# A change to a kernel

A Trainium2 kernel in raw Bass. Each change is traced through the code before it is run; then its result is given, and at the end why.

## The inputs

From the reference program:

~~~python
D_MODEL = 1024
BATCH = 1
SEQ = 256
DEPTH = 2
N_MIXERS = 2
N_MOBA = (DEPTH + 1) // 2
N_GDN = DEPTH // 2
MOBA_HEAD_DIM = 128
MOBA_HEADS = D_MODEL // MOBA_HEAD_DIM
MOBA_WIDTH = MOBA_HEADS * MOBA_HEAD_DIM
MOBA_BLOCK = 256
MOBA_TOP_K = 3
MOBA_Q_CHUNK = 64
MOBA_IN = 4 * MOBA_WIDTH
GDN_HEAD_DIM = 128
GDN_HEADS = D_MODEL // GDN_HEAD_DIM
GDN_WIDTH = GDN_HEADS * GDN_HEAD_DIM
GDN_CONV = 4
GDN_CHUNK = 64
GDN_IN = 4 * GDN_WIDTH + 2 * GDN_HEADS
DEEPNORM_ALPHA = (2.0 * DEPTH) ** 0.25
DEEPNORM_BETA = (8.0 * DEPTH) ** -0.25
LN_EPS = 1e-5
RMS_EPS = 1e-6
L2_EPS = 1e-6
ADA_INIT_SCALE = 0.1
NEG = -1e30
DEPTH_2 = 1
F32 = jnp.float32
EPS = 1e-6
MEM_LEN = 256
GRID_W = 64
CONV_W = 3
ML_HEADS = 4
ML_HEAD_DIM = 128
ML_WIDTH = ML_HEADS * ML_HEAD_DIM
ML_CHUNK = 64
NA_HEADS = 8
NA_HEAD_DIM = 64
NA_WIDTH = NA_HEADS * NA_HEAD_DIM
NA_WIN_ROWS_MAX = 8
NA_WIN_COLS = 16
XA_HEADS = 4
XA_HEAD_DIM = 128
XA_WIDTH = XA_HEADS * XA_HEAD_DIM
N_BRANCHES = 3
D_FF = 2816
def setup_inputs(seed=0):
    out = dict(first_inputs(seed))
    for name, value in second_inputs(seed + 1).items():
        if name != "x":
            out[name + "_2"] = value
    return out
def setup_inputs(seed=0):
    import zlib
    import numpy as np
    out = dict(_drawn_inputs(seed))
    spreads = {}
    factors = {'ln_g': 3.083,
     'gdn_norm_w': 25.836,
     'b_ml_igate_2': 64.0,
     'b_ml_conv_2': 21.582,
     'ml_norm_g_2': 19.131,
     'na_rpb_2': 28.637,
     'mem_norm_g_2': 8.0,
     'b_merge_gate_2': 8.0,
     'b_ffn_conv_2': 20.674,
     'ln_b': 4.091,
     'ffn_norm_g_2': 5.72}
    for name, (base, spread) in spreads.items():
        noise = np.random.default_rng([zlib.crc32(name.encode()), seed]).standard_normal(out[name].shape)
        drawn = base * np.exp(spread * noise) if base else spread * noise
        out[name] = __import__('jax').numpy.asarray(drawn.astype(out[name].dtype))
    for name, factor in factors.items():
        out[name] = (out[name] * factor).astype(out[name].dtype)
    return out
~~~

## The kernel

This version passes the check below. Parts that the changes do not touch are left out, as marked.

~~~python
from contextlib import ExitStack
import numpy as np
import concourse.bass as bass
from concourse import mybir
F32 = mybir.dt.float32
F32R = mybir.dt.float32r
ALU = mybir.AluOpType
ACT = mybir.ActivationFunctionType
X = mybir.AxisListType.X
P = 128
D = 1024
KT = D // P
S = 256
NEG = -1e30
DEPTH = 2
ALPHA = (2.0 * DEPTH) ** 0.25
LN_EPS = 1e-5
EPS = 1e-6
FF = 2816
FT = FF // P
UNIT = 8
GROUP = 4
PAIR = 2
RAW = 4
ADA = 48
LEVELS = 7
STAGES = [("moba_in", 32), ("moba_out", 8), ("gdn_in", 32), ("gdn_out", 8),
          ("mem_kv", 8), ("w_in", 32), ("merge", 24), ("branch", 12), ("w_out", 8), ("ffn_up", 44),
          ("ffn_down", 24)]
FIRST = {}
_n = 0
for _name, _count in STAGES:
    FIRST[_name] = _n
    _n += _count
UNITS = _n
LOADED = {n: 16 + f + (32 if f else 0) for n, f in FIRST.items()}
STRIDE = {n: 8 if n == "moba_in" else 4 for n in FIRST}
COUNT = dict(STAGES)
# ... lines 39 to 42 left out
PCOL = {}
# ... lines 44 to 49 left out
CCOL = {}
# ... lines 51 to 59 left out
        _program(nc, io, ctx)
def _program(nc, io, ctx):
# ... lines 62 to 71 stand in the diff
        ("_exp",): [("moba", 16), ("na", 16), ("xa", 8)],
        ("_high",): [("na", 8), ("xa", 4)],
        ("_turned", "_natural"): [("moba_v", 4), ("mem_v", 2), ("ml_v", 2), ("na_v", 2)],
        ("_hi", "_lo"): [(f"in{n}", KT) for n in range(6)] + [("in6m", 4), ("in7", KT), ("in8", KT), ("in9", FT)],
# ... lines 76 to 84 left out
    def sem(name):
        name = shared.get(name, name)
        if name not in sems:
            sems[name] = ctx.enter_context(nc.semaphore(name))
        return sems[name]
    def after(name, n):
        return sem(name), n + start.get(name, 0)
    raw = sb("raw", [P, RAW, PAIR * UNIT * P])
    w_hi = sb("w_hi", [P, GROUP, UNIT * P], F32R)
    w_lo = sb("w_lo", [P, GROUP, UNIT * P], F32R)
    in_hi = sb("in_hi", [P, FT, S], F32R)
    in_lo = sb("in_lo", [P, FT, S], F32R)
    x_t = sb("x_t", [P, KT, S])
    proj = sb("proj", [P, 32, S])
    params = sb("params", [P, NPARAM])
    consts = sb("consts", [P, NCONST])
    gdn_wg = sb("gdn_wg", [P, KT, 16])
    ml_wg = sb("ml_wg", [P, KT, 2 * ML_ROWS])
# ... lines 103 to 108 stand in the diff
    mcol = sb("mcol", [P, 2, 2, ML_ROWS])
    small = sb("small", [P, 2, 16])
    work = sb("work", [P, 5 * 1024])
    memkv = sb("memkv", [P, 8, S])
    mem_vnat = sb("mem_vnat", [P, 2, 4 * P])
    ps = ctx.enter_context(nc.psum_tensor("ps", [P, 8, 512], F32))
# ... lines 115 to 118 left out
    sq = area(0, KT, S)
    h_t = area(2048, KT, S)
# ... lines 121 to 124 left out
    bias = [area(4096, 2, S), area(4608, 2, S)]
# ... lines 126 to 140 left out
    ones = consts[:, CCOL["fw"]:CCOL["fw"] + P]
    def param(name, k=0, n=1, rows_=P):
        return params[0:rows_, PCOL[name] + k:PCOL[name] + k + n]
# ... lines 144 to 146 left out
    def half(bank, k):
        return ps[:, bank, k * S:(k + 1) * S]
    def flat(t):
        return t.rearrange("p a b -> p (a b)")
    loaded, hi_done, lo_done, unit_done, taken = (sem(n) for n in
        ("pair_loaded", "unit_hi", "unit_lo", "unit_multiplied", "bank_taken"))
    def all_taken(name, n=None):
        return GROUP + FIRST[name] + (COUNT[name] if n is None else n)
    block = ctx.enter_context(nc.Block())
    @block.sync
    def _(sp):
        sp.dma_start(params[:], io["params"]).then_inc(sem("params_in"), 16)
        sp.dma_start(consts[:], io["consts"]).then_inc(sem("consts_in"), 16)
        sp.dma_start(x_t[:], io["x_t"]).then_inc(sem("x_in"), 16)
        sp.dma_start(gdn_wg[:], io["gdn_wg"]).then_inc(sem("gate_w_in"), 16)
        sp.dma_start(ml_wg[:], io["ml_wg"]).then_inc(sem("gate_w_in"), 16)
        def load(g, src, i=None):
# ... lines 164 to 181 left out
        with sp.Fori(0, 8) as i:
            for c in range(RAW):
                src, first = (io["moba_in"], c) if c < 2 else (io["ada"], 6 + c)
                load(8 + c, src[bass.ds(i * 2 + first, 1)].rearrange("a p n -> (a p) n"), i)
        for name, units in STAGES[1:]:
# ... lines 187 to 190 left out
            done = head + (pairs - head) // RAW * RAW
# ... lines 192 to 195 left out
        sp.wait_ge(*after("final_done", KT))
        sp.dma_start(io["out"], proj[:, 0:KT, :]).then_inc(sem("out_stored"), 16)
# ... lines 198 to 215 stand in the diff
                for m, (b, k) in enumerate(blocks):
# ... lines 217 to 219 left out
        def sum_tiles(out, src, ready, name, tiles=KT):
            for k in range(tiles):
                pe.wait_ge(*after(ready, k + 1))
                mm = pe.matmul(out, ones, src[:, k, :], start=(k == 0), stop=(k == tiles - 1))
            mm.then_inc(sem(name), 1)
        def transposes(src, tiles, banks, name, per_bank=2):
            for t in range(tiles):
                bank = banks[(t // 2) % len(banks)]
# ... lines 228 to 263 left out
        def add_partitions(chunks, name):
            for c in range(chunks):
                for n in range(KT):
                    mm = pe.matmul(ps[:, 7, c * KT + n:c * KT + n + 1], acc[:, c, n * P:(n + 1) * P], ones[:, 0:1],
                                   start=True, stop=True)
            mm.then_inc(sem(name), 1)
# ... lines 270 to 277 stand in the diff
        transposes(proj[:, 16:24, :], 8, (4, 5, 6), "moba_v")
        pe.wait_ge(*after("moba_v_natural", 4))
# ... lines 280 to 299 stand in the diff
                mm = pe.transpose(ps[:, 6, (2 * n + c) * 8:(2 * n + c) * 8 + 8], rows[0:8, r, c * P:(c + 1) * P],
                                  ident[0:8, 0:8])
        mm.then_inc(sem("gdn_cols"), 1)
        for t in range(16):
# ... lines 304 to 306 left out
            pe.matmul(half(t % 4, 0), ones, gsq[:, t % 4, :], start=True, stop=True).then_inc(sem("gdn_sum"), 1)
# ... lines 308 to 346 left out
                        mm.then_inc(sem("gdn_p"), 1)
# ... lines 348 to 351 left out
                    mm.then_inc(sem("gdn_p"), 1)
# ... lines 353 to 398 left out
        for h in range(8):
            pe.wait_ge(*after("gdn_osq", h + 1))
# ... lines 401 to 414 stand in the diff
                               start=(k == 0), stop=(k == KT - 1))
# ... lines 416 to 422 stand in the diff
        for n in range(2):
# ... lines 424 to 457 left out
        for h in range(4):
            pe.wait_ge(*after("ml_hsq", h + 1))
            pe.matmul(half(h, 0), ones, gsq[:, h, :], start=True, stop=True).then_inc(sem("ml_hsum"), 1)
# ... lines 461 to 466 left out
        pe.wait_ge(*after("na_out", 8))
# ... lines 468 to 474 stand in the diff
        first = FIRST["branch"]
        for i in range(3):
            for u in range(GROUP):
                n = first + GROUP * i + u
                pe.wait_ge(lo_done, LOADED["branch"] + GROUP * i + u + 1)
                pe.wait_ge(taken, n + 1)
# ... lines 481 to 492 stand in the diff
                pe.wait_ge(lo_done, i * 12 + (LOADED["ffn_down"] + u + 1))
# ... lines 494 to 501 stand in the diff
        def link(ins):
            act_in[0] += 1
            ins.then_inc(sem("act_chain"), 1)
            act.wait_ge(*after("act_chain", act_in[0]))
        def high_part(r, u, i=None, stride=0):
            c = slice((r % PAIR) * UNIT * P, (r % PAIR + 1) * UNIT * P)
            if i is None:
                act.wait_ge(loaded, r // PAIR + 1)
                src = raw[:, (r // PAIR) % RAW, c]
            else:
                act.wait_ge(loaded, i * (stride // PAIR) + (r // PAIR + 1))
                slot = (i * (stride // PAIR) + r // PAIR) % RAW
                src = raw[:, bass.ds(slot, 1), c].rearrange("p a b -> p (a b)")
            act.copy(w_hi[:, u, :], src).then_inc(hi_done, 1)
        def high(name, n):
            if FIRST[name] + n >= GROUP:
                act.wait_ge(unit_done, FIRST[name] + n - GROUP + 1)
            high_part(LOADED[name] + n, n % GROUP)
        def project(name, evac, first_group=0, groups=None):
            first = FIRST[name]
            groups = COUNT[name] // GROUP if groups is None else groups
            with act.Fori(first_group, first_group + groups) as i:
                for u in range(GROUP):
                    act.wait_ge(unit_done, i * GROUP + (first + u + 1))
                    evac(i, u)
                    high_part(LOADED[name] + STRIDE[name] + u, u, i, STRIDE[name])
        def plain(dst):
            def evac(i, u):
                act.copy(dst[:, bass.ds(i * GROUP + u, 1), :], ps[:, u:u + 1, 0:S]).then_inc(taken, 1)
            return evac
        def split(tag, tiles, src, ready, ready_at, base=0):
# ... lines 533 to 543 stand in the diff
                           ).then_inc(sem(f"{tag}_root"), 1)
        def eps_col(eps):
            return small[:, 1, 15:16] if eps == LN_EPS else small[:, 1, 14:15]
        def gdn_root(act, t):
            act.wait_ge(*after("gdn_sum", t + 1))
# ... lines 549 to 558 stand in the diff
        act.wait_ge(*after("params_in", 16))
        act.activation(cs[:], param("c", 0, 8), ACT.Silu).then_inc(sem("cs_ready"), 1)
        act.wait_ge(*after("cs_ready", 1))
        for n in range(GROUP):
            high("moba_in", n)
# ... lines 564 to 571 left out
        def attention(name, heads, finish):
            for h in range(heads + 1):
                if h < heads:
                    act.wait_ge(*after(f"{name}_max", h + 1))
                    for qt in range(2):
                        act.activation(lg[h % 2][:, qt, :], lg[h % 2][:, qt, :], ACT.Exp,
                                       bias=small[:, 0, 4 * (h % 2) + qt:4 * (h % 2) + qt + 1],
# ... lines 579 to 582 left out
                if h < heads:
# ... lines 584 to 586 left out
                    act.copy(flat(pt), ps[:, 6, :]).then_inc(sem(f"{name}_pt"), 1)
        act.wait_ge(taken, all_taken("moba_in"))
        act.activation(proj[:, 24:32, :], proj[:, 24:32, :], ACT.Silu).then_inc(sem("moba_z"), 1)
        natural("moba_v", 8, (4, 5, 6), vnat)
        def moba_finish(h):
# ... lines 592 to 612 stand in the diff
        act.wait_ge(*after("gdn_z", 1))
        link(act.activation(rows[0:8, 1, :], rows[0:8, 0, :], ACT.Abs))
        link(act.activation(rows[0:8, 1, :], rows[0:8, 1, :], ACT.Exp, scale=-1.0))
        act.activation(rows[0:8, 1, :], rows[0:8, 1, :], ACT.Ln, bias=1.0).then_inc(sem("gdn_ln"), 1)
        def evac_conv(i, u):
            act.wait_ge(*after("conv_free", i * GROUP + (u + 1)))
# ... lines 619 to 624 stand in the diff
        act.wait_ge(*after("conv_free", GROUP + 24))
# ... lines 626 to 629 left out
        act.copy(gcol[:].rearrange("p a b c -> p (a b c)"), ps[:, 6, 0:32]).then_inc(sem("gdn_col_done"), 1)
        for t in range(16):
# ... lines 632 to 634 left out
            act.activation(gsq[:, t % 4, :], proj[:, t, :], ACT.Square).then_inc(sem("gdn_sq"), 1)
# ... lines 636 to 641 left out
        for sg in range(2):
# ... lines 643 to 666 left out
            act.copy(flat(u0), ps[:, 6, :]).then_inc(sem("gdn_u0s"), 1)
            act.wait_ge(*after("gdn_w", sg + 1))
            act.mul(flat(wn), ps[:, 7, :], -1.0).then_inc(sem("gdn_ws"), 1)
            for q in range(2):
                act.wait_ge(*after("gdn_ot", 2 * sg + q + 1))
                act.copy(flat(proj[:, 4 * sg + 2 * q:4 * sg + 2 * q + 2, :]), ps[:, 2 + q, :]).then_inc(sem("gdn_o"), 1)
        for h in range(8):
# ... lines 674 to 676 left out
            act.activation(gsq[:, h % 4, :], proj[:, h, :], ACT.Square).then_inc(sem("gdn_osq"), 1)
            if h >= 3:
# ... lines 679 to 697 stand in the diff
        link(act.activation(rows[:, 2, :], rows[:, 2, :], ACT.Exp, scale=-1.0))
        act.activation(rows[:, 2, :], rows[:, 2, :], ACT.Ln, bias=1.0).then_inc(sem("ml_ln"), 1)
        project("w_in", plain(proj))
        act.wait_ge(taken, all_taken("w_in"))
# ... lines 702 to 727 left out
        def high_of(name, base, h, rows_):
# ... lines 729 to 731 left out
            act.copy(in_hi[p0:p0 + rows_, base + t, :], ps[p0:p0 + rows_, 7, 0:S]).then_inc(sem(f"{name}_high"), 1)
# ... lines 733 to 735 left out
        def evac_gate(i, u):
            act.activation(proj[:, bass.ds(i * GROUP + u, 1), :], ps[:, u:u + 1, 0:S], ACT.Sigmoid,
                           bias=params[:, bass.ds(i * GROUP + (PCOL["merge_b"] + u), 1)]).then_inc(taken, 1)
        act.wait_ge(*after("in6m_lo", 4))
        project("merge", evac_gate)
        act.wait_ge(taken, all_taken("merge"))
# ... lines 742 to 749 stand in the diff
        with act.Fori(0, COUNT["ffn_up"] // GROUP) as i:
            for m in range(2):
                act.wait_ge(unit_done, i * GROUP + (first + 2 * m + 1))
                act.wait_ge(*after("ffn_pair_free", i * 2 + (m + 1)))
                act.copy(cin[m][:, 1:1 + S], ps[:, 2 * m, 0:S]).then_inc(taken, 1)
                act.wait_ge(unit_done, i * GROUP + (first + 2 * m + 2))
                act.copy(fbuf[m][:, 1, :], ps[:, 2 * m + 1, 0:S]).then_inc(taken, 1)
                for u in (2 * m, 2 * m + 1):
                    high_part(LOADED["ffn_up"] + GROUP + u, u, i, GROUP)
# ... lines 759 to 773 stand in the diff
        count = [0]
        def link(ins):
            count[0] += 1
            ins.then_inc(sem("dve_chain"), 1)
            dve.wait_ge(*after("dve_chain", count[0]))
# ... lines 779 to 786 left out
        def low(name, n):
            dve.wait_ge(hi_done, FIRST[name] + n + 1)
            low_part(unit_at(LOADED[name] + n), n % GROUP)
# ... lines 790 to 792 left out
        def project(name, before=None, first_group=0, groups=None):
            groups = COUNT[name] // GROUP if groups is None else groups
            with dve.Fori(first_group, first_group + groups) as i:
                for u in range(GROUP):
                    if before:
                        before(i, u)
                    low_in_loop(name, i, u)
        def split(tag, tiles, src, base=0):
            for k in range(tiles):
                dve.wait_ge(*after(f"{tag}_hi", k + 1))
                dve.tensor_tensor(in_lo[:, base + k, :], src(k), in_hi[:, base + k, :].bitcast(F32), ALU.subtract
                                  ).then_inc(sem(f"{tag}_lo"), 1)
        def h_tile(k):
            return h_t[:, k, :]
# ... lines 807 to 825 left out
        def modulation(at, chunks, name):
# ... lines 827 to 830 left out
            scale = flat_mod[:, one_plus:one_plus + KT]
            link(dve.tensor_scalar(scale, scale, 1.0, None, ALU.add))
        modulation(0, 2, "mod_first")
        dve.wait_ge(*after("x_in", 16))
        for k in range(KT):
# ... lines 836 to 842 stand in the diff
                r = LOADED["moba_in"] + GROUP + u
                dve.wait_ge(loaded, i * (8 // PAIR) + (r // PAIR + 1))
                dve.wait_ge(lo_done, i * 8 + r)
                a = acc[:, bass.ds(i // 2, 1), :].rearrange("p a b -> p (a b)")
                dve.scalar_tensor_tensor(a, unit_at(r, i, 8), cs[:, bass.ds((i % 2) * GROUP + u, 1)], a,
                                         ALU.mult, ALU.add).then_inc(lo_done, 1)
            for u in range(GROUP):
# ... lines 850 to 855 stand in the diff
                    dve.wait_ge(*after(f"{name}_scores", h + 1))
# ... lines 857 to 865 left out
                    for qt in range(2):
                        ins = dve.tensor_scalar(lg[h % 2][:, qt, :], lg[h % 2][:, qt, :], a[:, qt:qt + 1], None, ALU.mult)
# ... lines 868 to 876 left out
        def moba_logits(h):
            for qt in range(2):
                ins = dve.scalar_tensor_tensor(lg[h % 2][:, qt, :], half(4 + h % 2, qt), float(P) ** -0.5,
                                               strip("neg", qt), ALU.mult, ALU.add)
            ins.then_inc(sem("moba_logits"), 1)
        def moba_finish(h):
# ... lines 883 to 885 left out
            dve.tensor_tensor(gated[h % 2], half(7, 0), proj[:, 24 + h, :], ALU.mult).then_inc(sem("moba_out"), 1)
            dve.wait_ge(*after("in1_hi", h + 1))
            dve.tensor_tensor(in_lo[:, h, :], gated[h % 2], in_hi[:, h, :].bitcast(F32), ALU.subtract
# ... lines 889 to 920 stand in the diff
        dve.tensor_scalar(rows[0:8, 0, :], ps[0:8, 6, 0:S], param("dt_bias", 0, 1, 8), None, ALU.add
                          ).then_inc(sem("gdn_z"), 1)
        dve.wait_ge(*after("gdn_ln", 1))
        link(dve.scalar_tensor_tensor(rows[0:8, 0, :], rows[0:8, 0, :], 0.0, rows[0:8, 1, :], ALU.max, ALU.add))
        dve.wait_ge(*after("gdn_a", 1))
        link(dve.tensor_scalar(rows[0:8, 0, :], rows[0:8, 0, :], gexp[0:8, 2, 0:1], -1.0, ALU.mult, ALU.mult))
        for c in range(2):
            ins = dve.tensor_tensor_scan(rows[0:8, 2, c * P:(c + 1) * P], rows[0:8, 4, c * P:(c + 1) * P],
                                         rows[0:8, 0, c * P:(c + 1) * P], 0.0, ALU.add, ALU.add)
        ins.then_inc(sem("gdn_rows"), 1)
        def conv(i, u):
            first = FIRST["gdn_in"]
# ... lines 933 to 999 left out
        for h in range(8):
            dve.wait_ge(*after("gdn_rms", h + 1))
            link(dve.reciprocal(rb[:, h % 4, :], rb[:, h % 4, :]))
# ... lines 1003 to 1016 stand in the diff
        dve.tensor_scalar(rows[:, 1, :], ps[0:ML_ROWS, 7, 0:S], param("b_fg", 0, 1, ML_ROWS), None, ALU.add
                          ).then_inc(sem("ml_pre"), 1)
        dve.wait_ge(*after("ml_ln", 1))
        link(dve.scalar_tensor_tensor(rows[:, 1, :], rows[:, 1, :], 0.0, rows[:, 2, :], ALU.min, ALU.subtract))
# ... lines 1021 to 1090 left out
        first = FIRST["branch"]
        for n in range(COUNT["branch"]):
# ... lines 1093 to 1095 left out
            gate = proj[:, 8 * b + 2 * u:8 * b + 2 * u + 2, :]
            dst = h_t[:, 2 * u:2 * u + 2, :]
            if b == 0:
                ins = dve.tensor_tensor(dst, gate, out, ALU.mult)
            else:
                ins = dve.tensor_tensor(gate, gate, out, ALU.mult)
            ins.then_inc(taken, 1)
            if b:
                dve.wait_ge(taken, all_taken("branch", n + 1))
                ins = dve.tensor_tensor(dst, dst, gate, ALU.add).then_inc(sem("merged"), 1)
            else:
# ... lines 1107 to 1118 stand in the diff
            dve.memset(cin[m][:, 1 + S:2 + S], 0.0).then_inc(sem("edges"), 1)
        dve.wait_ge(*after("edges", GROUP + 4))
        dve.sem_inc(sem("ffn_pair_free"), 2)
        first = FIRST["ffn_up"]
        with dve.Fori(0, COUNT["ffn_up"] // GROUP) as i:
            for m in range(2):
                dve.wait_ge(taken, i * GROUP + (GROUP + first + 2 * m + 1))
# ... lines 1126 to 1133 left out
                for u in (2 * m, 2 * m + 1):
                    low_in_loop("ffn_up", i, u)
                dve.wait_ge(*after("ffn_gelu", i * 2 + (m + 1)))
                dve.wait_ge(taken, i * GROUP + (GROUP + first + 2 * m + 2))
                dve.tensor_tensor(proj[:, bass.ds(i * 2 + m, 1), :], fbuf[m][:, 0:1, :], fbuf[m][:, 1:2, :], ALU.mult
# ... lines 1139 to 1155 stand in the diff
                g = 2 * sg + p
                for m in range(2):
                    pool.wait_ge(*after("gdn_qe", 2 * g + m + 1))
                    ins = pool.tensor_tensor(qg[:, 2 * p + m, :], qg[:, 2 * p + m, :], proj[:, 2 * g + m, P:S], ALU.mult)
                ins.then_inc(sem("gdn_qg"), 1)
            for lv in range(LEVELS):
                for p in range(2):
# ... lines 1163 to 1169 left out
                    else:
                        pool.wait_ge(*after("gdn_p", n - 1))
# ... lines 1172 to 1174 left out
                    if lv == 0:
                        pool.wait_ge(*after("gdn_a0", g + 1))
# ... lines 1177 to 1184 stand in the diff
                for qt in range(2):
                    pool.tensor_tensor(eb[:, 2 * d + qt, :], eb[:, 2 * d + qt, :], strip(name, qt), ALU.mult
                                       ).then_inc(sem("ml_masked"), 1)
        pool.wait_ge(*after("ml_hsum", 4))
        for h in range(8):
            if h >= 2:
                pool.wait_ge(*after("na_logits", h - 1))
            pool.dma_start(bias[h % 2], io["na_bias"][h]).then_inc(sem("na_bias_in"), 16)
# ... lines 1193 to 1198 stand in the diff
    out = {
# ... lines 1200 to 1227 left out
def kernel(**inputs):
# ... lines 1229 to 1232 left out
    w_in = t["w_in_2"][0]
# ... lines 1234 to 1252 left out
    a["x_t"] = _tiles(t["x"][0])
# ... lines 1254 to 1278 left out
    io = {n: nc.dram_tensor(f"in_{n}", v.shape, F32, kind="ExternalInput").ap() for n, v in a.items()}
    io["out"] = nc.dram_tensor("out_t", (P, KT, S), F32, kind="ExternalOutput").ap()
# ... lines 1281 to 1284 left out
~~~

## The check

Each version is built for the chip and then run in the instruction-level simulator with its race detector on. The run must end, and the outputs must be finite and agree with the reference within bounds. A version can fail by a data race, a semaphore race, a deadlock, NaN or inf, wrong values, a read of memory that it has not written, or a refusal by the build. The simulator fills memory that was never written with NaN and refuses most reads of bytes that still belong to an earlier tile. The race detector takes semaphore waits and drains, with what follows from them, as order. Queue order serves between TensorE's matmuls and transposes, except in the row-tile case below; on another engine it does not order a compute instruction's write after an earlier compute instruction's read, whatever the distance. It also counts as data races, when nothing orders them, two engines on one PSUM bank and 32-partition quadrant, reads included; two matmuls from different row tiles of one tiling mode into one bank and quadrant; and two Pool instructions in which different Q7 cores both read or both write the same 16 partitions, the cores being counted from each operand's start partition. A wait on an engine's compute instruction covers its earlier compute instructions. Most reads of SBUF or PSUM bytes last written under another tensor's name are refused, padding included.

## Change 1, to the kernel above

~~~diff
--- before.py
+++ after.py
@@ -62,10 +62,10 @@
     def sb(name, shape, dt=F32):
         return ctx.enter_context(nc.sbuf_tensor(name, shape, dt))
     turns = {
-        ("_res",): [("ln0", KT), ("ln1", KT), ("ffn", KT), ("final", KT)],
+        ("_total",): [(n, KT - 1) for n in ("ln0", "ln1", "ffn", "final")],
         ("_sum",): [("ln0", 1), ("ln1", 1)],
-        ("_root", "_sumsq"): [("ln0", 1), ("ln1", 1), ("mem", 1), ("mix", 1), ("ffn", 1), ("final", 1)],
-        ("_sq",): [(n, KT) for n in ("ln0", "ln1", "mem", "mix", "ffn", "final")],
+        ("_root", "_sumsq"): [("ln0", 1), ("mem", 1), ("ln1", 1), ("mix", 1), ("ffn", 1), ("final", 1)],
+        ("_sq",): [(n, KT) for n in ("ln0", "mem", "ln1", "mix", "ffn", "final")],
         ("_centred", "_scaled", "_x"): [("ln0", KT), ("ln1", KT)],
         ("_scores", "_logits", "_max", "_probs", "_turned_p", "_pt", "_pv", "_out"):
             [("moba", 8), ("na", 8), ("xa", 4)],
@@ -103,6 +103,7 @@
     cs = sb("cs", [P, KT])
     mod = sb("mod", [P, 2, 24])
     stat = sb("stat", [P, 2, S])
+    ln_bias = sb("ln_bias", [P, 2, KT])
     rows = sb("rows", [ML_ROWS, 6, S])
     gcol = sb("gcol", [P, 2, 2, 8])
     gexp = sb("gexp", [P, 3, 8])
@@ -198,18 +199,29 @@
         sp.wait_ge(*after("out_stored", 16))
     @block.tensor
     def _(pe):
-        def project(name, a_hi, a_lo, first_in=0, width=S):
+        def unit(u, tag=None, base=0):
+            for n, (w, a) in enumerate(((w_hi, in_hi), (w_hi, in_lo), (w_lo, in_hi))):
+                for k in range(UNIT):
+                    if tag and n < 2:
+                        pe.wait_ge(*after(f"{tag}_{('hi', 'lo')[n]}", k + 1))
+                    mm = pe.matmul(half(u, 0), w[:, u, k * P:(k + 1) * P], a[:, base + k, :],
+                                   start=(n == 0 and k == 0), stop=(n == 2 and k == UNIT - 1))
+            mm.then_inc(unit_done, 1)
+        def project(name, tag, first_group=0, groups=None):
             first = FIRST[name]
-            with pe.Fori(0, COUNT[name] // GROUP) as i:
+            groups = COUNT[name] // GROUP if groups is None else groups
+            with pe.Fori(first_group, first_group + groups) as i:
                 for u in range(GROUP):
                     pe.wait_ge(lo_done, i * STRIDE[name] + (LOADED[name] + u + 1))
                     pe.wait_ge(taken, i * GROUP + (first + u + 1))
-                    out = ps[:, u, 0:width]
-                    for n, (w, a) in enumerate(((w_hi, a_hi), (w_hi, a_lo), (w_lo, a_hi))):
-                        for k in range(UNIT):
-                            mm = pe.matmul(out, w[:, u, k * P:(k + 1) * P], a[:, first_in + k, :],
-                                           start=(n == 0 and k == 0), stop=(n == 2 and k == UNIT - 1))
-                    mm.then_inc(unit_done, 1)
+                    unit(u, tag if u == 0 else None)
+        def project_short(name, tag, base=0, between={}):
+            for n in range(COUNT[name]):
+                pe.wait_ge(lo_done, LOADED[name] + n + 1)
+                pe.wait_ge(taken, FIRST[name] + n + 1)
+                unit(n % GROUP, tag if n == 0 else None, base)
+                if n in between:
+                    between[n]()
         def split_mm(out, u, blocks, start, stop):
             last = len(blocks) - 1
             for n, (w, a) in enumerate(((w_hi, in_hi), (w_hi, in_lo), (w_lo, in_hi))):
@@ -270,8 +282,7 @@
         pe.wait_ge(*after("consts_in", 16))
         pe.wait_ge(lo_done, 16)
         add_partitions(2, "mod_first")
-        pe.wait_ge(*after("in0_lo", KT))
-        project("moba_in", in_hi, in_lo)
+        project("moba_in", "in0")
         pe.wait_ge(lo_done, LOADED["moba_out"])
         add_partitions(4, "mod_rest")
         pe.wait_ge(taken, all_taken("moba_in"))
@@ -280,20 +291,22 @@
         pe.wait_ge(*after("mod_read", 1))
         attention("moba", 8, lambda h: proj[:, h, :], lambda h: proj[:, 8 + h, :],
                   lambda h, kt: vnat[:, kt, h * P:(h + 1) * P])
-        pe.wait_ge(*after("in1_lo", KT))
-        project("moba_out", in_hi, in_lo)
-        def norm_sums(tag, centred):
-            if centred:
-                sum_tiles(half(4, 0), x_t, f"{tag}_res", f"{tag}_sum")
+        project("moba_out", "in1")
+        def sum_total(bank, tag, name):
+            pe.wait_ge(*after(f"{tag}_total", KT - 1))
+            pe.matmul(half(bank, 0), ones, stat[:, 0, :], start=True, stop=True).then_inc(sem(name), 1)
+        def sum_squares(tag):
             sum_tiles(half(5, 0), sq, f"{tag}_sq", f"{tag}_sumsq")
-        norm_sums("ln0", True)
-        pe.wait_ge(*after("in2_lo", KT))
+        sum_total(4, "ln0", "ln0_sum")
+        sum_squares("ln0")
+        pe.wait_ge(*after("h1", KT))
+        pe.wait_ge(*after("gate_w_in", 32))
         for r in range(2):
             for k in range(KT):
                 mm = pe.matmul(ps[0:8, 6 + r, 0:S], gdn_wg[:, k, 8 * r:8 * r + 8], h_t[:, k, :],
                                start=(k == 0), stop=(k == KT - 1))
         mm.then_inc(sem("gdn_gates"), 1)
-        project("gdn_in", in_hi, in_lo)
+        project("gdn_in", "in2")
         pe.wait_ge(*after("gdn_rows", 2))
         for n, r in enumerate((2, 3)):
             for c in range(2):
@@ -401,14 +414,10 @@
             if h >= 4:
                 pe.wait_ge(*after("gdn_rms", h - 3))
             pe.matmul(half(h % 4, 0), ones, gsq[:, h % 4, :], start=True, stop=True).then_inc(sem("gdn_osum"), 1)
-        pe.wait_ge(*after("in3_lo", KT))
-        project("gdn_out", in_hi, in_lo)
-        norm_sums("ln1", True)
-        norm_sums("mem", False)
-        pe.wait_ge(*after("in4_lo", KT))
-        project("mem_kv", in_hi, in_lo)
-        norm_sums("mix", False)
-        pe.wait_ge(*after("in5_lo", KT))
+        project_short("gdn_out", "in3", between={2: lambda: sum_squares("mem")})
+        sum_total(4, "ln1", "ln1_sum")
+        project_short("mem_kv", "in4", base=8, between={1: lambda: sum_squares("ln1"), 4: lambda: sum_squares("mix")})
+        pe.wait_ge(*after("mix_h", KT))
         for r in range(2):
             for k in range(KT):
                 mm = pe.matmul(ps[0:ML_ROWS, 6 + r, 0:S], ml_wg[:, k, ML_ROWS * r:ML_ROWS * (r + 1)], h_t[:, k, :],
@@ -416,7 +425,7 @@
         mm.then_inc(sem("ml_gates"), 1)
         pe.wait_ge(taken, all_taken("mem_kv"))
         transposes(memkv[:, 4:8, :], 4, (4, 5), "mem_v")
-        project("w_in", in_hi, in_lo)
+        project("w_in", "in5")
         pe.wait_ge(taken, all_taken("w_in"))
         pe.wait_ge(*after("mem_v_natural", 2))
         pe.wait_ge(*after("ml_gate_rows", 1))
@@ -468,7 +477,7 @@
         attention("xa", 4, lambda h: proj[:, 28 + h, :], lambda h: memkv[:, h, :],
                   lambda h, kt: mem_vnat[:, kt, h * P:(h + 1) * P])
         pe.wait_ge(*after("ml_rms", 4))
-        project("merge", in_hi, in_lo)
+        project("merge", None)
         pe.wait_ge(*after("in6m_lo", 4))
         pe.wait_ge(*after("na_out", 8))
         pe.wait_ge(*after("xa_out", 4))
@@ -481,12 +490,9 @@
                 for t in range(2):
                     mm = split_mm(half(u, t), u, [(4 * t + k, 8 + 4 * i + k) for k in range(4)], True, True)
                 mm.then_inc(unit_done, 1)
-        pe.wait_ge(*after("in7_lo", KT))
-        project("w_out", in_hi, in_lo)
-        norm_sums("ffn", False)
-        pe.wait_ge(*after("in8_lo", KT))
-        project("ffn_up", in_hi, in_lo)
-        pe.wait_ge(*after("in9_lo", FT))
+        project("w_out", "in7")
+        sum_total(5, "ffn", "ffn_sumsq")
+        project("ffn_up", "in8")
         first = FIRST["ffn_down"]
         with pe.Fori(0, 2) as i:
             for u in range(12):
@@ -494,8 +500,10 @@
                 if u % 3 == 0:
                     pe.wait_ge(taken, i * 4 + (first + u // 3 + 1))
                 blocks = [(b, 8 * (u % 3) + b) for b in range(UNIT if u % 3 < 2 else FT - 2 * UNIT)]
+                if u < 3:
+                    pe.wait_ge(*after("in9_lo", blocks[-1][1] + 1))
                 split_mm(ps[:, u // 3, 0:S], u % GROUP, blocks, u % 3 == 0, u % 3 == 2).then_inc(unit_done, 1)
-        norm_sums("final", False)
+        sum_total(5, "final", "final_sumsq")
     @block.scalar
     def _(act):
         act_in = [0]
@@ -533,11 +541,15 @@
             for k in range(tiles):
                 act.wait_ge(*after(ready, ready_at(k)))
                 act.copy(in_hi[:, base + k, :], src(k)).then_inc(sem(f"{tag}_hi"), 1)
+        def square(tag, src, k):
+            act.activation(sq[:, k, :], src[:, k, :], ACT.Square).then_inc(sem(f"{tag}_sq"), 1)
         def squares(tag, src, ready=None):
             for k in range(KT):
                 if ready:
                     act.wait_ge(*after(ready, k + 1))
-                act.activation(sq[:, k, :], src[:, k, :], ACT.Square).then_inc(sem(f"{tag}_sq"), 1)
+                square(tag, src, k)
+        def root_table():
+            link(act.activation(small[:, 1, 13:14], eps_col(EPS), ACT.Sqrt))
         def root(tag, eps):
             act.wait_ge(*after(f"{tag}_sumsq", 1))
             act.activation(stat[:, 1, :], half(5, 0), ACT.Sqrt, bias=eps_col(eps), scale=1.0 / D
@@ -549,10 +561,13 @@
             if t >= 4:
                 act.wait_ge(*after("gdn_unit", t - 3))
             act.activation(rb[:, t % 4, :], half(t % 4, 0), ACT.Sqrt, bias=eps_col(EPS)).then_inc(sem("gdn_len"), 1)
+        def gated_high(k):
+            act.wait_ge(*after("gdn_gated", k + 1))
+            act.copy(in_hi[:, k, :], proj[:, k, :]).then_inc(sem("in3_hi"), 1)
         def gdn_out_root(act, h):
             act.wait_ge(*after("gdn_osum", h + 1))
             if h >= 4:
-                act.wait_ge(*after("gdn_gated", h - 3))
+                gated_high(h - 4)
             act.activation(rb[:, h % 4, :], half(h % 4, 0), ACT.Sqrt, bias=eps_col(EPS), scale=1.0 / P
                            ).then_inc(sem("gdn_rms"), 1)
         act.sem_inc(taken, GROUP)
@@ -592,21 +607,19 @@
             act.wait_ge(*after("moba_out", h + 1))
             act.copy(in_hi[:, h, :], gated[h % 2]).then_inc(sem("in1_hi"), 1)
         attention("moba", 8, moba_finish)
-        project("moba_out", plain(proj))
-        def layer_norm(tag, layer, out_h):
-            squares(tag, x_t, f"{tag}_centred")
-            root(tag, LN_EPS)
-            for k in range(KT):
-                act.wait_ge(*after(f"{tag}_scaled", k + 1))
-                act.activation(x_t[:, k, :], sq[:, k, :], ACT.Identity, bias=param("ln_b", 8 * layer + k)
-                               ).then_inc(sem(f"{tag}_x"), 1)
-            if out_h:
-                for k in range(KT):
-                    act.wait_ge(*after(f"{tag}_x", k + 1))
-                    act.activation(h_t[:, k, :], x_t[:, k, :], ACT.Identity, bias=mod[:, 1, k:k + 1],
-                                   scale=mod[:, 1, 8 + k:9 + k]).then_inc(sem("h1"), 1)
-        layer_norm("ln0", 0, True)
-        split("in2", KT, lambda k: h_t[:, k, :], "h1", lambda k: k + 1)
+        root_table()
+        for n in range(KT):
+            high("moba_out", n + GROUP)
+        squares("ln0", x_t, "ln0_centred")
+        root("ln0", LN_EPS)
+        for k in range(KT + 1):
+            if k < KT:
+                act.wait_ge(*after("ln0_scaled", k + 1))
+                act.activation(h_t[:, k, :], sq[:, k, :], ACT.Identity, bias=ln_bias[:, 0, k:k + 1],
+                               scale=mod[:, 1, 8 + k:9 + k]).then_inc(sem("h1"), 1)
+            if k >= 1:
+                act.wait_ge(*after("h1", k))
+                act.copy(in_hi[:, k - 1, :], h_t[:, k - 1, :]).then_inc(sem("in2_hi"), 1)
         act.activation(gexp[0:8, 2, 0:1], param("a_log", 0, 1, 8), ACT.Exp).then_inc(sem("gdn_a"), 1)
         act.wait_ge(*after("gdn_gates", 1))
         act.activation(rows[0:8, 3, :], ps[0:8, 7, 0:S], ACT.Sigmoid).then_inc(sem("gdn_rows"), 1)
@@ -619,6 +632,7 @@
             act.copy(cin[u][:, 3:3 + S], ps[:, u, 0:S])
             act.activation(proj[:, bass.ds(i * GROUP + u, 1), :], ps[:, u:u + 1, 0:S], ACT.Copy,
                            scale=params[:, bass.ds(i * GROUP + (PCOL["gdn_conv"] + 72 + u), 1)]).then_inc(taken, 1)
+        act.wait_ge(*after("ln0_x", KT))
         project("gdn_in", evac_conv, groups=6)
         project("gdn_in", plain(proj), first_group=6, groups=2)
         act.wait_ge(taken, all_taken("gdn_in"))
@@ -679,19 +693,39 @@
                 gdn_out_root(act, h - 3)
         for h in range(5, 8):
             gdn_out_root(act, h)
-        split("in3", KT, lambda k: proj[:, k, :], "gdn_gated", lambda k: k + 1)
-        project("gdn_out", plain(proj))
-        layer_norm("ln1", 1, False)
+        for h in range(4, 8):
+            gated_high(h)
         act.wait_ge(*after("mem_in", 16))
-        act.wait_ge(*after("ln1_x", KT))
         squares("mem", proj[:, 8:16, :])
-        root("mem", EPS)
-        split("in4", KT, lambda k: h_t[:, k, :], "mem_h", lambda k: k + 1)
-        project("mem_kv", plain(memkv))
-        act.wait_ge(*after("ln1_x", KT))
-        squares("mix", x_t)
-        root("mix", EPS)
-        split("in5", KT, lambda k: h_t[:, k, :], "mix_h", lambda k: k + 1)
+        for n in range(KT):
+            high("gdn_out", n + GROUP)
+            if n == 3:
+                root("mem", EPS)
+            if n in (4, 5):
+                for k in range(4 * (n - 4), 4 * (n - 3)):
+                    act.wait_ge(*after("mem_h", k + 1))
+                    act.copy(in_hi[:, 8 + k, :], h_t[:, k, :]).then_inc(sem("in4_hi"), 1)
+        squares("ln1", x_t, "ln1_centred")
+        for n in range(KT):
+            act.wait_ge(unit_done, FIRST["mem_kv"] + n + 1)
+            act.copy(memkv[:, n, :], half(n % GROUP, 0)).then_inc(taken, 1)
+            high("mem_kv", n + GROUP)
+            if n == 1:
+                root("ln1", LN_EPS)
+                for k in range(KT + 1):
+                    if k < KT:
+                        act.wait_ge(*after("ln1_scaled", k + 1))
+                        act.activation(x_t[:, k, :], sq[:, k, :], ACT.Identity, bias=param("ln_b", 8 + k)
+                                       ).then_inc(sem("ln1_x"), 1)
+                    if k >= 1:
+                        act.wait_ge(*after("ln1_x", k))
+                        square("mix", x_t, k - 1)
+            if n == 4:
+                root("mix", EPS)
+            if n in (5, 6):
+                for k in range(4 * (n - 5), 4 * (n - 4)):
+                    act.wait_ge(*after("mix_h", k + 1))
+                    act.copy(in_hi[:, k, :], h_t[:, k, :]).then_inc(sem("in5_hi"), 1)
         natural("mem_v", 4, (4, 5), mem_vnat)
         act.wait_ge(*after("ml_pre", 2))
         link(act.activation(rows[:, 2, :], rows[:, 1, :], ACT.Abs))
@@ -742,8 +776,11 @@
         for n in range(COUNT["branch"]):
             high("branch", n + GROUP)
         split("in7", KT, lambda k: h_t[:, k, :], "merged", lambda k: 9 + k // 2)
-        project("w_out", plain(proj))
-        squares("ffn", x_t, "ffn_res")
+        root_table()
+        for n in range(KT):
+            high("w_out", n + GROUP)
+            act.wait_ge(taken, all_taken("w_out", n + 1))
+            square("ffn", x_t, n)
         root("ffn", EPS)
         split("in8", KT, lambda k: h_t[:, k, :], "ffn_h", lambda k: k + 1)
         first = FIRST["ffn_up"]
@@ -759,15 +796,17 @@
                 act.wait_ge(*after("ffn_conv", i * 6 + (3 * m + 3)))
                 act.activation(fbuf[m][:, 0, :], fbuf[m][:, 0, :], ACT.Gelu_apprx_tanh,
                                bias=params[:, bass.ds(i * 2 + (PCOL["ffn_conv_b"] + m), 1)]).then_inc(sem("ffn_gelu"), 1)
+        act.wait_ge(unit_done, first + COUNT["ffn_up"])
         split("in9", FT, lambda k: proj[:, k, :], "ffn_pair_free", lambda k: 2 + k + 1)
         first = FIRST["ffn_down"]
         for n in range(COUNT["ffn_down"]):
-            if n % 3 == 2:
-                act.wait_ge(unit_done, first + n + 1)
-                act.copy(proj[:, 22 + n // 3, :], ps[:, (n // 3) % 4, 0:S]).then_inc(taken, 1)
             if first + n + GROUP < UNITS:
                 high("ffn_down", n + GROUP)
-        squares("final", x_t, "final_res")
+            if n == 2:
+                root_table()
+            if n % 3 == 2:
+                act.wait_ge(taken, all_taken("ffn_down", n // 3 + 1))
+                square("final", x_t, n // 3)
         root("final", EPS)
     @block.vector
     def _(dve):
@@ -836,7 +875,6 @@
             dve.tensor_scalar(h_t[:, k, :], x_t[:, k, :], mod[:, 0, 8 + k:9 + k], mod[:, 0, k:k + 1], ALU.mult, ALU.add
                               ).then_inc(sem("h0"), 1)
         split("in0", KT, h_tile)
-        dve.tensor_scalar(x_t[:], x_t[:], ALPHA, None, ALU.mult).then_inc(sem("x_alpha"), 1)
         dve.wait_ge(*after("acc_zero", 1))
         with dve.Fori(0, 8) as i:
             for u in range(GROUP):
@@ -850,6 +888,9 @@
                 low_in_loop("moba_in", i, u)
         modulation(2, 4, "mod_rest")
         dve.sem_inc(sem("mod_read"), 1)
+        link(dve.tensor_tensor(ln_bias[:, 0, :], param("ln_b", 0, KT), mod[:, 1, 8:16], ALU.mult))
+        link(dve.tensor_tensor(ln_bias[:, 0, :], ln_bias[:, 0, :], mod[:, 1, 0:8], ALU.add))
+        link(dve.tensor_scalar(ln_bias[:, 1, :], param("ln_b", 0, KT), ALPHA, None, ALU.mult))
         def attention(name, heads, logits, finish):
             for h in range(heads + 1):
                 if h < heads:
@@ -889,32 +930,44 @@
                               ).then_inc(sem("in1_lo"), 1)
         dve.wait_ge(*after("moba_z", 1))
         attention("moba", 8, moba_logits, moba_finish)
-        project("moba_out")
-        def layer_norm(tag, layer, name):
-            dve.wait_ge(taken, all_taken(name))
+        def residual(name, n, gate=None, unit=None):
+            y = half(n % GROUP, 0)
+            dve.wait_ge(unit_done, FIRST[name] + (n if unit is None else unit) + 1)
+            if gate is None:
+                dve.tensor_tensor(x_t[:, n, :], x_t[:, n, :], y, ALU.add).then_inc(taken, 1)
+            else:
+                dve.scalar_tensor_tensor(x_t[:, n, :], y, gate, x_t[:, n, :], ALU.mult, ALU.add).then_inc(taken, 1)
+        def centre(tag):
+            dve.wait_ge(*after(f"{tag}_sum", 1))
             for k in range(KT):
-                dve.scalar_tensor_tensor(x_t[:, k, :], proj[:, k, :], mod[:, layer, 16 + k:17 + k], x_t[:, k, :],
-                                         ALU.mult, ALU.add).then_inc(sem(f"{tag}_res"), 1)
-            dve.wait_ge(*after(f"{tag}_sum", 1))
-            link(dve.tensor_scalar(stat[:, 0, :], half(4, 0), 1.0 / D, None, ALU.mult))
-            for k in range(KT):
-                dve.tensor_tensor(x_t[:, k, :], x_t[:, k, :], stat[:, 0, :], ALU.subtract
-                                  ).then_inc(sem(f"{tag}_centred"), 1)
+                dve.scalar_tensor_tensor(x_t[:, k, :], half(4, 0), -1.0 / D, x_t[:, k, :], ALU.mult, ALU.add
+                                         ).then_inc(sem(f"{tag}_centred"), 1)
+        def invert(tag):
             dve.wait_ge(*after(f"{tag}_root", 1))
             link(dve.reciprocal(stat[:, 1, :], stat[:, 1, :]))
-            for k in range(KT):
-                dve.scalar_tensor_tensor(sq[:, k, :], x_t[:, k, :], param("ln_g", 8 * layer + k), stat[:, 1, :],
-                                         ALU.mult, ALU.mult).then_inc(sem(f"{tag}_scaled"), 1)
-        def rms(tag, src, dst, gain, done):
-            dve.wait_ge(*after(f"{tag}_root", 1))
-            link(dve.reciprocal(stat[:, 1, :], stat[:, 1, :]))
-            for k in range(KT):
-                dve.scalar_tensor_tensor(dst[:, k, :], src[:, k, :], param(gain, k), stat[:, 1, :],
-                                         ALU.mult, ALU.mult).then_inc(sem(done), 1)
-        layer_norm("ln0", 0, "moba_out")
-        split("in2", KT, h_tile)
-        dve.wait_ge(*after("h1", KT))
-        dve.tensor_scalar(x_t[:], x_t[:], ALPHA, None, ALU.mult).then_inc(sem("x_alpha"), 1)
+        def scaled(src, dst, gain, k, done):
+            dve.scalar_tensor_tensor(dst[:, k, :], src[:, k, :], param(gain[0], gain[1] + k),
+                                     stat[:, 1, :], ALU.mult, ALU.mult).then_inc(sem(done), 1)
+        def low_input(tag, k, src, base=0):
+            dve.wait_ge(*after(f"{tag}_hi", k + 1))
+            dve.tensor_tensor(in_lo[:, base + k, :], src, in_hi[:, base + k, :].bitcast(F32), ALU.subtract
+                              ).then_inc(sem(f"{tag}_lo"), 1)
+        dve.wait_ge(*after("x_alpha", 1))
+        for n in range(KT):
+            residual("moba_out", n, mod[:, 0, 16 + n:17 + n])
+            low("moba_out", n + GROUP)
+        centre("ln0")
+        invert("ln0")
+        for k in range(KT + 2):
+            if k < KT:
+                scaled(x_t, sq, ("ln_g", 0), k, "ln0_scaled")
+            if k >= 2:
+                low_input("in2", k - 2, h_tile(k - 2))
+        dve.wait_ge(*after("ln0_scaled", KT))
+        for k in range(KT):
+            dve.tensor_scalar(x_t[:, k, :], sq[:, k, :], ALPHA, ln_bias[:, 1, k:k + 1], ALU.mult, ALU.add
+                              ).then_inc(sem("ln0_x"), 1)
+        dve.wait_ge(*after("ln0_x", KT))
         for m in range(GROUP):
             dve.memset(cin[m][:, 0:3], 0.0).then_inc(sem("edges"), 1)
         dve.wait_ge(*after("gdn_gates", 1))
@@ -1003,14 +1056,34 @@
             link(dve.scalar_tensor_tensor(proj[:, h, :], proj[:, h, :], param("gdn_norm"), rb[:, h % 4, :],
                                           ALU.mult, ALU.mult))
             dve.tensor_tensor(proj[:, h, :], proj[:, h, :], proj[:, 24 + h, :], ALU.mult).then_inc(sem("gdn_gated"), 1)
-        split("in3", KT, lambda k: proj[:, k, :])
-        project("gdn_out")
-        layer_norm("ln1", 1, "gdn_out")
-        rms("mem", proj[:, 8:16, :], h_t, "mem_norm", "mem_h")
-        split("in4", KT, h_tile)
-        project("mem_kv")
-        rms("mix", x_t, h_t, "mix_norm", "mix_h")
-        split("in5", KT, h_tile)
+            if h >= 1:
+                low_input("in3", h - 1, proj[:, h - 1, :])
+        low_input("in3", KT - 1, proj[:, KT - 1, :])
+        for n in range(KT):
+            residual("gdn_out", n, mod[:, 1, 16 + n:17 + n])
+            low("gdn_out", n + GROUP)
+            if n == 3:
+                invert("mem")
+            if n in (3, 4):
+                for k in range(4 * (n - 3), 4 * (n - 2)):
+                    scaled(proj[:, 8:16, :], h_t, ("mem_norm", 0), k, "mem_h")
+            if n in (5, 6):
+                for k in range(4 * (n - 5), 4 * (n - 4)):
+                    low_input("in4", k, h_tile(k), base=8)
+        centre("ln1")
+        for n in range(KT):
+            low("mem_kv", n + GROUP)
+            if n == 1:
+                invert("ln1")
+                for k in range(KT):
+                    scaled(x_t, sq, ("ln_g", 8), k, "ln1_scaled")
+            if n == 4:
+                invert("mix")
+                for k in range(KT):
+                    scaled(x_t, h_t, ("mix_norm", 0), k, "mix_h")
+            if n in (5, 6):
+                for k in range(4 * (n - 5), 4 * (n - 4)):
+                    low_input("in5", k, h_tile(k))
         dve.wait_ge(*after("ml_gates", 1))
         dve.tensor_scalar(rows[:, 0, :], ps[0:ML_ROWS, 6, 0:S], param("b_ig", 0, 1, ML_ROWS), None, ALU.add
                           ).then_inc(sem("ml_pre"), 1)
@@ -1107,12 +1180,15 @@
                 dve.sem_inc(sem("merged"), 1)
             low("branch", n + GROUP)
         split("in7", KT, h_tile)
-        project("w_out")
-        dve.wait_ge(taken, all_taken("w_out"))
-        for k in range(KT):
-            dve.tensor_tensor(x_t[:, k, :], x_t[:, k, :], proj[:, k, :], ALU.add).then_inc(sem("ffn_res"), 1)
-        rms("ffn", x_t, h_t, "ffn_norm", "ffn_h")
-        split("in8", KT, h_tile)
+        for n in range(KT):
+            residual("w_out", n)
+            low("w_out", n + GROUP)
+        invert("ffn")
+        for k in range(KT + 2):
+            if k < KT:
+                scaled(x_t, h_t, ("ffn_norm", 0), k, "ffn_h")
+            if k >= 2:
+                low_input("in8", k - 2, h_tile(k - 2))
         dve.wait_ge(*after("in8_lo", KT))
         for m in range(2):
             dve.memset(cin[m][:, 0:1], 0.0).then_inc(sem("edges"), 1)
@@ -1139,17 +1215,31 @@
                                   ).then_inc(sem("ffn_pair_free"), 1)
         split("in9", FT, lambda k: proj[:, k, :])
         first = FIRST["ffn_down"]
-        for n in range(COUNT["ffn_down"] - GROUP):
-            low("ffn_down", n + GROUP)
+        for n in range(COUNT["ffn_down"]):
+            if n % 3 == 2:
+                residual("ffn_down", n // 3, unit=n)
+            if first + n + GROUP < UNITS:
+                low("ffn_down", n + GROUP)
+        invert("final")
         for k in range(KT):
-            dve.wait_ge(taken, GROUP + first + k + 1)
-            dve.tensor_tensor(x_t[:, k, :], x_t[:, k, :], proj[:, 22 + k, :], ALU.add).then_inc(sem("final_res"), 1)
-        rms("final", x_t, proj, "final_norm", "final_done")
+            scaled(x_t, proj, ("final_norm", 0), k, "final_done")
     @block.gpsimd
     def _(pool):
         pool.wait_ge(*after("in0_lo", KT))
         pool.memset(acc[:], 0.0).then_inc(sem("acc_zero"), 1)
+        pool.wait_ge(*after("h0", KT))
+        pool.tensor_scalar(x_t[:], x_t[:], ALPHA, None, ALU.mult).then_inc(sem("x_alpha"), 1)
+        def total(tag, src, ready):
+            for k in range(1, KT):
+                pool.wait_ge(*ready(k))
+                if k == 1:
+                    ins = pool.tensor_tensor(stat[:, 0, :], src[:, 0, :], src[:, 1, :], ALU.add)
+                else:
+                    pool.wait_ge(*after(f"{tag}_total", k - 1))
+                    ins = pool.tensor_tensor(stat[:, 0, :], stat[:, 0, :], src[:, k, :], ALU.add)
+                ins.then_inc(sem(f"{tag}_total"), 1)
         pool.wait_ge(*after("consts_in", 16))
+        total("ln0", x_t, lambda k: (taken, all_taken("moba_out", k + 1)))
         pool.wait_ge(*after("gdn_unit", 16))
         for sg in range(2):
             for p in range(2):
@@ -1177,8 +1267,9 @@
                         incl = consts[:, CCOL["bw"] + P:CCOL["bw"] + 2 * P].rearrange(
                             "p (a b) -> p a b", a=1).to_broadcast([P, 4, P])
                         pool.tensor_tensor(aqk[p], aqk[p], incl, ALU.mult).then_inc(sem("gdn_aqk"), 1)
-        pool.wait_ge(*after("in3_lo", KT))
+        pool.wait_ge(*after("gdn_p", 4 * LEVELS))
         pool.dma_start(proj[:, 8:16, :], io["mem_t"]).then_inc(sem("mem_in"), 16)
+        total("ln1", x_t, lambda k: (taken, all_taken("gdn_out", k + 1)))
         for h in range(4):
             pool.wait_ge(*after("ml_exp", h + 1))
             for d, name in enumerate(("fw", "bw")):
@@ -1193,6 +1284,8 @@
             pool.wait_ge(*after("na_bias_in", 16 * (h + 1)))
             mask = consts[:, CCOL["colmask"]:CCOL["colmask"] + S].rearrange("p (a b) -> p a b", a=1).to_broadcast([P, 2, S])
             pool.tensor_tensor(bias[h % 2], bias[h % 2], mask, ALU.add).then_inc(sem("na_bias"), 1)
+        total("ffn", sq, lambda k: after("ffn_sq", k + 1))
+        total("final", sq, lambda k: after("final_sq", k + 1))
 def _constants():
     i, j = np.meshgrid(np.arange(P), np.arange(P), indexing="ij")
     one, zero = np.ones((P, P)), np.zeros((P, P))
~~~

### Trace

**Step 1. The diff, hunk by hunk.**
- `turns`: `_res` becomes `_total` (7 each). `mem` moves before `ln1` in `_root`, `_sumsq`, `_sq`.
- New SBUF `ln_bias`, 64 bytes per partition.
- PE: `unit` waits per tile on `{tag}_hi` and `{tag}_lo`. `project` takes a tag, and `project_short` unrolls 8 units with a `base`.
- PE callers: blanket waits `in*_lo` go. `sum_total` uses `stat[:, 0]` into bank 4 or 5, and squares stay on bank 5. `mem_kv` reads tiles 8 to 15. `ffn_down` waits per block.
- ACT: `square`, `root_table` (writes `small[:, 1, 13]`), `gated_high` inside `gdn_out_root`. The stages `moba_out`, `gdn_out`, `w_out`, `ffn_down` lose their evacuations, and ln0 writes `h_t` straight from `sq`.
- DVE: `residual` reads PSUM banks 0 to 3 and increments `taken`. `centre`, `invert`, `scaled`, `low_input` replace the norms, and `ln_bias` is computed.
- Pool: ALPHA scaling of `x_t`, four `total` chains, and the mem DMA now waits on `gdn_p`.

**Step 2. Start of `x_t`.** Does Pool scale `x_t` before DVE has read it? `pool.wait_ge(*after("h0", KT))` comes after DVE's eight `h0` instructions, and DVE waits `x_alpha` before `residual`. Both sides are ordered. Pool's operands are in SBUF only, so no PSUM rule is touched.

**Step 3. `taken` from two engines in `moba_out`.** ACT gives 4 + 32 = 36. DVE then gives 37 to 44. `total("ln0")` waits 38 at k=1 and 44 at k=7. PE's unit 4 waits 37, which is the residual that read bank 0. ACT's next increments belong to `gdn_in`, whose first matmul needs `in2_hi`, which follows `ln0_total` 7 and so `taken` 44. No mixed increments can meet a wait.

**Step 4. ln0.** `centre` rewrites `x_t` after `ln0_sum`. PE sums after `ln0_total` 7, so Pool's reads are over. `scaled` overwrites `sq` only after `ln0_root`, which follows `ln0_sumsq`. DVE's later write of `x_t` comes behind `dve.wait_ge(*after("ln0_scaled", KT))`, closing its own write after read. Algebra: `sq*scale + (ln_b*scale + shift)` equals the old two-stage result, and `ALPHA*sq + ALPHA*ln_b` equals the old scaled `x_t`. `ln_bias` is written through `link` before the attention.

**Step 5. Interleave in ln0.** DVE at k=2 waits `in2_hi` 1. ACT makes that at its k=1, which needs `ln0_scaled` 2, already issued. At k=9 DVE waits `in2_hi` 8, which ACT makes at k=8 from `h1` 8. There is no cycle.

**Step 6. `gdn_out_root` and deadlock.** ACT's order is osq 0..3, root 0, osq 4, root 1, osq 5, root 2, osq 6, root 3, osq 7, root 4, roots 5 to 7. DVE at h=1 waits `in3_hi` 1. ACT makes it inside root 4 after `gdn_gated` 1, which DVE gave at h=0. Root 5 needs `gdn_gated` 2, given before DVE's wait for `in3_hi` 1. Root 7 needs `gdn_gated` 4, which needs `in3_hi` 2 from root 5. It progresses.

**Step 7. Banks in the same place.** The root now reads:
`gated_high(h - 4)`, whose copy ends in `.then_inc(sem("in3_hi"), 1)`, and only then
`act.activation(rb[:, h % 4, :], half(h % 4, 0), ACT.Sqrt, ...)`.
For h=4 the copy of tile 0 raises `in3_hi` to 1 while the read of `half(0, 0)` has yet to run. Can anybody write bank 0 on the strength of that 1?

The PE lines after the last `gdn_osum` matmul go directly to `project_short("gdn_out", "in3", ...)`. For n=0 they wait:
- `lo_done >= LOADED["gdn_out"] + 1`: the weight split made in the last `gdn_in` group, long met;
- `taken >= FIRST["gdn_out"] + 1`: met once `gdn_in`'s units were evacuated;
- `in3_hi` at 1.

Then comes `pe.matmul(half(0, 0), w_hi..., start=True)`, a write to bank 0.

**Step 8. Is PE held back by its earlier waits?** Its last `gdn_osum` (h=7) waits `gdn_osq` 8 and `gdn_rms` 4. ACT issues osq 7 before root 4, and `gdn_rms` 4 comes from root 3. Neither covers `gdn_rms` 5, the read of bank 0 for h=4. The first wait that would cover it is the one for `in3_hi` 2, since the copy of tile 1 sits in root 5, behind that read in ACT's strict FIFO; this applies to the second matmul (k=1), not the first. The removed `pe.wait_ge(*after("in3_lo", KT))` used to cover all eight reads. `taken` says nothing about the gated norm's bank reads, because those count in `gdn_rms`.

So ACT's read of `ps` bank 0, partitions 0 to 127, and PE's `start=True` write of the same bytes are unordered. ACT's own FIFO puts the read right after the copy that frees PE, so the two fall close together. The Trainium skill's PSUM page says two engines on one bank and quadrant at once raise a collision and are not arbitrated. The written values could also replace the sum of squares of head 4.

Banks 1 to 3: units 1 to 3 follow all of unit 0's matmuls, which wait up to `in3_hi` 8. The copies of tiles 4 to 7 follow root 7, so those banks are safe. The fault is bank 0 alone.

**Step 9. Remaining places.**
- Mem DMA on `gdn_p` 28: whether PE reads `proj[:, 8:16]` after that lies in lines left out.
- `in4` in tiles 8 to 15 while `gdn_out` reads 0 to 7: disjoint. `in5_hi` is written after all `gdn_out` units are done.
- `stat[:, 1]`: ACT waits `mem_h` 8 before root ln1, and `ln1_scaled` 8 before root mix.
- `gdn_out` to `mem_kv`: `sum_total(4, "ln1", ...)` needs all eight DVE increments of `taken` before ACT adds any.
- `ffn_down`: ACT waits for the last `ffn_up` unit before rewriting `in_hi`, and `in9_lo` 8, 16, 22 cover the blocks.
- The `small` column 13 write is followed by a wait through `link`.

**Step 10. Weighing.** The bank 0 pair in step 8 is unordered on every schedule, and all its lines are printed. The mem DMA is only open. Earlier stages trace clean. The forecast is a reported data race in PSUM bank 0 between the h=4 Sqrt on ACT and the first `gdn_out` matmul.

Verdict before the run: it fails with a data race (chance of passing: 4 in 100).

### Result

The version failed with a data race.

~~~text
PsumBankConflict: PSUM bank conflict (core 0): PE WRITE(ps) and the earlier Activation READ(ps) both use PSUM bank 0, partitions 0-31, and nothing orders them: the earlier instruction is Activation instruction #361 and engine PE is only synchronized with Activation instructions through #360.
Prior Instruction I-4532 : ACT Activation out=[dt.float32@work_set+1024:[[5120, 128], [1, 256]]] in=[dt.float32@ps_set:[[4096, 128], [1, 256]], dt.float32@small_set+30:[[32, 128], [1, 1]], 0.0078125, 0] func=ActivationFunctionType.Sqrt  update:S[gdn_rms]++1
Current Instruction I-1822 :  PE Matmult wait:S[turn_hi]>=25 out=[dt.float32@ps_set:[[4096, 128], [1, 256]]] in=[dt.float32r@in_hi_set:[[5632, 128], [1, 256]], dt.float32r@w_hi_set:[[4096, 128], [1, 128]]] start_tensor_calc=True stop_tensor_calc=False tile_size=(128, 128) tile_position=(0, 0) 
~~~

## Trying a fix

Steps 7 and 8 found this fault. Activation #361, which updates `gdn_rms`, is the h=4 Sqrt reading bank 0; PE's `turn_hi` wait at 25 is `in3_hi` 1, reaching only #360, the copy. The copy must follow that read, while the `gdn_gated` wait stays before the Sqrt rewrites `rb`.

~~~diff
--- before.py
+++ after.py
@@ -568,7 +568,9 @@
             act.wait_ge(*after("gdn_osum", h + 1))
             if h >= 4:
-                gated_high(h - 4)
+                act.wait_ge(*after("gdn_gated", h - 3))
             act.activation(rb[:, h % 4, :], half(h % 4, 0), ACT.Sqrt, bias=eps_col(EPS), scale=1.0 / P
                            ).then_inc(sem("gdn_rms"), 1)
+            if h >= 4:
+                gated_high(h - 4)
         act.sem_inc(taken, GROUP)
         act.wait_ge(*after("params_in", 16))
~~~

`in3_hi` 1 now comes after the h=4 Sqrt, so PE's existing wait covers the bank 0 read; units 1 to 3 still follow `in3_hi` 8. Counts stay the same. DVE gives `gdn_gated` 2 before it waits for `in3_hi` 1, so roots 4 and 5 cannot lock. The remaining risk is a later fault that the early stop hid, above all the mem DMA behind `gdn_p`, whose readers are partly left out. Chance of passing: 82 in 100.

The patched version passed the check.

The run confirms the cure: with the same waits and counts, `in3_hi` 1 now follows the h = 4 read of bank 0. The patched version was not run on a chip. Copies of tiles 1 to 3 also move behind the Sqrt of heads 5 to 7, which banks 1 to 3 did not need; what is given up is the chance to hand over a tile before that Sqrt. The mem DMA's left-out readers remain unproven by the printed lines.

## Why change 1 failed

The deciding rule is that two engines on one PSUM bank and 32-partition quadrant must be ordered; it stands in the check and in the Trainium skill's PSUM page. Before the change, `pe.wait_ge(*after("in3_lo", KT))` came after all eight reads, because the old `split("in3", ...)` followed every root. On a chip, that page reports a collision error and mostly wrong read data when the accesses overlap, and the matmul could also overwrite head 4's sum of squares. A run on a chip can therefore give wrong values; neither version was run on one.

The trace in hindsight. The forecast was right, and steps 7 and 8 decided it. Restricting the fault to bank 0 also recounts: units 1 to 3 come behind waits up to `in3_hi` 8, whose copies follow root 7. One false step: step 1 says "blanket waits `in*_lo` go", yet `pe.wait_ge(*after("in6m_lo", 4))` stays; it did not affect the verdict. Step 9's mem DMA doubt rested on left-out lines. The patched version leaves that wait on `gdn_p` as it was and passes, which settles it as far as the check goes.

To carry over. When a blanket wait for prepared operands becomes a per-tile wait, list the other engines' accesses that it also covered. For each matmul that a tile's increment now frees, check whether that increment comes before an access of the PSUM bank and quadrant that the matmul writes.
